# A change to a kernel

A Trainium2 kernel in raw Bass. Each change is traced through the code before it is run; then its result is given, and at the end why.

## The inputs

From the reference program:

~~~python
D_MODEL = 1024
BATCH = 1
SEQ = 2048
DEPTH = 1
CTX_LEN = 256
GRID_W = 64
W_LRU = D_MODEL // 2
W_POOL = D_MODEL // 4
W_CONF = D_MODEL // 4
W_MIX = W_LRU + W_POOL + W_CONF
LRU_HEADS = 8
LRU_HD = W_LRU // LRU_HEADS
LRU_CONV = 4
LRU_C = 8.0
POOL_WINDOWS = (2, 4, 8, 16)
POOL_GROUPS = len(POOL_WINDOWS)
POOL_GD = W_POOL // POOL_GROUPS
CONF_K = 31
IN_WIDTHS = (W_LRU, W_LRU, W_POOL, W_POOL, W_CONF, W_CONF, W_CONF)
N_IN = sum(IN_WIDTHS)
IN_SPLITS = tuple(int(v) for v in np.cumsum(IN_WIDTHS)[:-1])
EPS = 1e-6
LN_EPS = 1e-5
kernel_name = "hybrid_lru_pool_conformer_dit"
~~~

The reference program's inputs, by name, type and shape:

~~~text
x: float32 [1, 2048, 1024]
c: float32 [1, 1024]
ctx: float32 [1, 256, 1024]
c_ctx: float32 [1024]
w_mod: float32 [1, 1024, 3072]
b_mod: float32 [1, 3072]
g_pre: float32 [1, 1024]
w_in: float32 [1, 1024, 2304]
lru_conv_w: float32 [1, 4, 512]
lru_conv_b: float32 [1, 512]
lru_wa: float32 [1, 2, 8, 64, 64]
lru_ba: float32 [1, 2, 512]
lru_wx: float32 [1, 2, 8, 64, 64]
lru_bx: float32 [1, 2, 512]
lru_lambda: float32 [1, 2, 512]
pool_w: float32 [1, 4, 64, 64]
pool_scale: float32 [1, 256]
conf_dw: float32 [1, 31, 256]
conf_dw_b: float32 [1, 256]
conf_ln_g: float32 [1, 256]
conf_ln_b: float32 [1, 256]
conf_pw: float32 [1, 256, 256]
w_out: float32 [1, 1024, 1024]
g_post: float32 [1, 1024]
~~~

## The kernel

This version passes the check below. Parts that the changes do not touch are left out, as marked.

~~~python
import concourse.bass as bass
from concourse import mybir
from contextlib import ExitStack
P = 128
D = 1024
SEQ = 2048
CTX = 256
KD = D // P
CH = 512
NCH = SEQ // CH
TPC = CH // P
NT_IN = 18
# ... lines 13 to 16 left out
PH = 8
EPS = 1e-6
LN_EPS = 1e-5
PAR = {}
_n = 0
for _name, _w in (("c", 16), ("b_mod", 16), ("g_pre", 8), ("lru_ba", 8), ("lru_bx", 8), ("lam", 8),
                  ("conv_w", 16), ("conv_b", 4), ("pool_scale", 2), ("conf_dw", 2 * CONF_K),
                  ("conf_dw_b", 2), ("ln_g", 2), ("ln_b", 2), ("pool_edge", 32)):
    PAR[_name] = _n
    _n += _w
N_PAR = _n
ORDER = [0, 1, 12, 14, 13, 15, 2, 3, 8, 9, 4, 5, 6, 7, 10, 11, 16, 17]
UNITS = [(o, c) for c in range(NCH) for o in (0, 1)] + [(o, c) for o in range(2, NT_IN) for c in range(NCH)]
N_CU = N_LRU
def unit_of(tile, chunk):
    return N_CU + UNITS.index((ORDER.index(tile), chunk))
STEPS = N_LRU * (NCH + 1)
PIECES = ["ctx", 1, 0, NCH - 1, 2]
LAST_PIECE = [0, 3, 4, 4, 4]
LAST_USE = [0, 3, NCH, NCH, 3]
CONF_FIRST = 3
GATES_AFTER = [8 + 2 * min(q, CONF_FIRST) + 3 * max(q - CONF_FIRST, 0) for q in range(STEPS)]
CONF_JOBS = [(i, c) for i in (0, 1) for c in range(NCH)]
TAPS_IN_STEP = [13, 14, 17, 14, 13]
def tap_plan():
    taps = [(j, k) for j in range(len(CONF_JOBS)) for k in range(CONF_K)]
    plan = [[] for _ in range(STEPS)]
    for q in range(CONF_FIRST, STEPS):
        n = TAPS_IN_STEP[q % (NCH + 1)] if q + 1 < STEPS else len(taps)
        plan[q], taps = taps[:n], taps[n:]
    first = [min(q for q in range(STEPS) if (j, 0) in plan[q]) for j in range(len(CONF_JOBS))]
# ... lines 48 to 53 stand in the diff
def splits_before(q):
    t, s = divmod(q, NCH + 1)
    return (2 * NCH + 1) * t + (2 * s - 1 if s else 0)
def mixer_kernel(nc, x, ctx, par, w_mod, b_gate, g_post, w_in, gate_w, pool_w, conf_pw, w_out,
                 pos_row, pos_col, u_dram, uc_dram, cv_dram, y_dram, out):
    f32 = mybir.dt.float32
    f32r = mybir.dt.float32r
    ACT = mybir.ActivationFunctionType
    ALU = mybir.AluOpType
    es = ExitStack()
    with es:
        base = (nc.sbuf_base + 31) // 32 * 32
        end = nc.sbuf_usable_end
        def at(name, shape, off, dt=f32):
            return nc.alloc_sbuf_tensor_at(name, shape, dt, offset=off)
        class Area:
            def __init__(self, off, limit):
                self.off, self.limit = off, limit
            def take(self, name, shape, dt=f32):
                t = at(name, shape, self.off, dt)
                n = 4
                for v in shape[1:]:
                    n *= v
                self.off += (n + 31) // 32 * 32
                assert self.off <= self.limit, (name, self.off, self.limit)
                return t
        fixed = Area(base, end)
        x0 = fixed.off
        xTh = fixed.take("xTh", [P, KD, SEQ], f32r)
# ... lines 83 to 126 left out
        pv = a4.take("pv", [P, CH + 2 * PH])
        pa = a4.take("pa", [P, CH + 2 * PH])
        pb = a4.take("pb", [P, CH + 2 * PH])
        pdh = a4.take("pdh", [P, CH], f32r)
        pdl = a4.take("pdl", [P, CH], f32r)
        py = a4.take("py", [P, CH])
# ... lines 133 to 145 left out
        wg = at("wg", [P, KD, D], z1 + 32768)
        ab = Area(w0, r0)
        wor = ab.take("wor", [P, 2, D])
        yb = ab.take("yb", [P, 3, CH])
        gb = ab.take("gb", [P, 3, CH])
        crep = ab.take("crep", [P, KD, P])
# ... lines 152 to 173 left out
        bank = [es.enter_context(nc.psum_tensor(f"bank{i}", [P, CH], f32)) for i in range(8)]
# ... lines 175 to 178 left out
        junk = bank[2:4]
        lmu, lvar, lpo, pmb = bank[2], bank[3], bank[4:6], bank[6:8]
        ob = [bank[2:4], bank[4:6], bank[6:8]]
        gob = bank[0:2]
        def sem(name):
            return es.enter_context(nc.semaphore(name))
        s_par, s_id, s_posc = sem("params_in"), sem("ident_ready"), sem("poscol_in")
        s_wm = [sem(f"wmod_in{m}") for m in range(8)]
        s_mrow, s_modT = sem("mod_rows"), sem("mod_turned")
        s_cs, s_mod, s_sc, s_kl = sem("silu_c"), sem("mod_psum"), sem("scales_ready"), sem("lru_consts")
        s_xin = [sem(f"x_in{g}") for g in range(NCH + 1)]
        s_pr, s_pad, s_pcd = sem("posrow_in"), sem("posrow_added"), sem("poscol_added")
        s_sqh, s_ssum, s_el = sem("squares_half"), sem("square_sums"), sem("exp_lam")
        s_oss = sem("out_square_sum")
        s_sq, s_sd, s_xh = sem("squares"), sem("rms_root"), sem("xhat_ready")
        s_tp, s_f, s_hh, s_hl = sem("transposed"), sem("modulated"), sem("hT_hi"), sem("hT_lo")
        s_wr, s_whi, s_wlo = sem("w_raw_in"), sem("w_hi"), sem("w_lo")
        s_pu, s_ev = sem("unit_done"), sem("unit_evacuated")
        s_us = [sem(f"u_stored{b}") for b in range(2)]
        s_gz, s_gw, s_gwh, s_gwl = sem("gatew_zeroed"), sem("gatew_in"), sem("gatew_hi"), sem("gatew_lo")
        s_v, s_cv = [sem(f"v_in{b}") for b in range(2)], sem("convolved")
        s_sh, s_sl, s_pg, s_sig = sem("split_hi"), sem("split_lo"), sem("gates_done"), sem("sigmoids")
        s_aq, s_exp, s_m2, s_rt = sem("a_and_q"), sem("tanhs"), sem("one_minus_a2"), sem("roots")
        s_ix, s_st, s_ya, s_ys = sem("gated_input"), sem("scan_done"), sem("y_added"), sem("y_stored")
        s_cgs, s_ct = sem("conf_sigmoid"), sem("conf_taps")
        s_cl, s_cst = [sem(f"conf_in{b}") for b in range(2)], [sem(f"conf_stored{b}") for b in range(2)]
        s_dve = sem("dve_chain")
        s_pool = sem("pool_chain")
        s_tw, s_twz, s_twh, s_twl = sem("tailw_in"), sem("tailw_zero"), sem("tailw_hi"), sem("tailw_lo")
# ... lines 208 to 213 stand in the diff
        s_wg, s_cr, s_gmm, s_gbc, s_gpo = sem("wgate_in"), sem("c_repeated"), sem("gate_product"), sem("gate_row"), sem("gpost_in")
        s_yg = [sem(f"yg_in{b}") for b in range(3)]
        s_sg, s_z, s_zh, s_zl = sem("gate_silu"), sem("z_ready"), sem("z_hi"), sem("z_lo")
        s_om, s_osq, s_ort, s_ot = sem("out_product"), sem("out_squares"), sem("out_root"), sem("out_scaled")
        s_xr = [sem(f"xres_in{b}") for b in range(2)]
        s_xp, s_of = sem("xres_pos"), sem("out_final")
        s_out = [sem(f"out_stored{b}") for b in range(2)]
        s_p2c = sem("poscol2_in")
        block = es.enter_context(nc.Block())
        GROUPS = [("ctx", CTX // P)] + [(c, TPC) for c in range(NCH)]
        def tiles_before(g):
            return 0 if g == 0 else CTX // P + TPC * (g - 1)
        def group_cols(g):
            return (c3, c3 + CTX) if g == 0 else ((g - 1) * CH, g * CH)
        def rows(g, i, k0, k1):
            if g == 0:
                return cbuf[:, i, k0:k1, :]
            a = (g - 1) * CH + i * P
            return xg[:, k0:k1, a:a + P]
        def low_place(g, k):
            return hcl[:, k, :] if g == 0 else xTl[:, k, (g - 1) * CH:g * CH]
        def slices(ap):
            return ap.rearrange("p (k j) -> p k j", j=P)
        def early_w(t):
            if t < 2:
                return wh[:, t], wl[:, t]
            a = c3 + CTX + (t - 2) * P
            return xTh[:, :, a:a + P], ewl[:, t - 2]
        W_JOBS = [(t, early_w(t)) for t in range(4)] + [(ORDER[o], (wh[:, o % 2], wl[:, o % 2])) for o in range(2, NT_IN)]
        def w_slot_free(w):
            if w < 4:
                return 0
            o = w - 2 - 2
            return N_CU + max(n for n, (oo, c) in enumerate(UNITS) if oo == o) + 1
        def w_job_of(o):
            return o if o < 2 else o + 2
        def step_chunks(s):
            return (None, None) if s == 0 else (s - 1, NCH - s)
        def xc_piece(c):
            return xc[:, 0:CTX] if c is None or c == "ctx" else xc[:, CTX + c * CH:CTX + (c + 1) * CH]
        LN_JOBS = list(range(NCH))
# ... lines 255 to 270 stand in the diff
        STAGE5 = []
        for n, (c, i) in enumerate(TILES):
            STAGE5.append(("tile", n))
            if c + 1 < NCH:
                STAGE5 += [("item", (c + 1) * KD + m) for m in range(3 * i, min(3 * i + 3, KD))]
        @block.sync
        def _(sp):
            sp.dma_start(prm[:], par).then_inc(s_par, 16)
            def load_rows(g):
                src = ctx if g == 0 else x[(g - 1) * CH:g * CH, :]
                for i in range(GROUPS[g][1]):
                    sp.dma_start(rows(g, i, 0, KD), src[i * P:(i + 1) * P, :].rearrange("p (k j) -> p k j", j=P)).then_inc(s_xin[g], 16)
            def load_pos(g):
                if g >= 2:
                    sp.wait_ge(s_pad, TPC * (g - 1))
                sp.dma_start(posr[:], pos_row[g - 1]).then_inc(s_pr, 16)
            def load_w(w):
                if w >= 1:
                    sp.wait_ge(s_wlo, w)
                sp.dma_start(wraw[:], w_in[W_JOBS[w][0]]).then_inc(s_wr, 16)
            def store_out(n):
                sp.wait_ge(s_of, n + 1)
                sp.dma_start(out[n * P:(n + 1) * P, :], tout[:, n % 2, :]).then_inc(s_out[n % 2], 16)
            for m in range(8):
                sp.dma_start(wm[:, m], w_mod[m]).then_inc(s_wm[m], 16)
                if m == 0:
                    load_w(0)
                if m == 1:
                    load_rows(0)
                if m == 3:
                    load_w(1)
                if m == 5:
                    load_rows(1)
                    load_pos(1)
                    sp.dma_start(posc[:], pos_col).then_inc(s_posc, 16)
# ... lines 306 to 309 left out
            load_w(3)
            load_rows(4)
            load_pos(3)
            def store_u(U):
                sp.wait_ge(s_ev, U + 1)
                if U < N_CU:
                    dst, n = uc_dram[U], CTX
                else:
                    o, c = UNITS[U - N_CU]
                    dst, n = u_dram[ORDER[o], :, c * CH:(c + 1) * CH], CH
                sp.dma_start(dst, ustage[:, U % 2, 0:n]).then_inc(s_us[U % 2], 16)
            for U in range(N_CU):
                store_u(U)
            for n in range(GATES_AFTER[-1] + 1):
                if n == 0:
                    load_pos(4)
                if n == 3:
                    load_w(4)
                store_u(N_CU + n)
                if n % 4 == 2 and n >= 6:
                    load_w((n + 2) // 4 + 3)
            def load_item(n):
                c, k = ITEMS[n]
                if n >= 3:
                    sp.wait_ge(s_zl, n - 2)
                if c == 0 and k == 4:
                    sp.wait_ge(s_pys, 32)
                if c == 0 and k == 6:
                    sp.wait_ge(s_lys, 32)
# ... lines 339 to 344 stand in the diff
                    sp.wait_ge(s_wlo, len(W_JOBS))
# ... lines 346 to 359 stand in the diff
                        load_w((n + 2) // 4 + 3)
                if kind == "pmm":
                    i, c = POOL_JOBS[n]
                    sp.wait_ge(s_pye, n + 1)
                    sp.dma_start(y_dram[4 + i, :, c * CH:(c + 1) * CH], pyo[:]).then_inc(s_pys, 16)
                if kind == "pw":
                    sp.wait_ge(s_lye, 2 * n + 2)
                    for i in range(2):
                        sp.dma_start(y_dram[6 + i, :, n * CH:(n + 1) * CH], ly[:, i, :]).then_inc(s_lys, 16)
            sp.wait_ge(s_lye, 2 * NCH)
            sp.wait_ge(s_lys, 32 * NCH)
            sp.wait_ge(s_pys, 32 * NCH)
            sp.dma_start(gbc[:], b_gate.partition_broadcast(P)).then_inc(s_gpo, 16)
            sp.dma_start(gpo[:], g_post.partition_broadcast(P)).then_inc(s_gpo, 16)
            sp.dma_start(posc2[:], pos_col).then_inc(s_p2c, 16)
            for kind, n in STAGE5:
                if kind == "item":
                    load_item(n)
                else:
                    if n >= 2:
                        sp.wait_ge(s_of, n - 1)
                    sp.dma_start(xres[:, n % 2, :], x[n * P:(n + 1) * P, :]).then_inc(s_xr[n % 2], 16)
                    sp.dma_start(posr2[:, n % 2, :], pos_row[n // TPC, :, n % TPC, :]).then_inc(s_xr[n % 2], 16)
                    if n >= 1:
                        store_out(n - 1)
            store_out(len(TILES) - 1)
            for b in range(2):
                sp.wait_ge(s_out[b], 16 * len(TILES) // 2)
        @block.gpsimd
        def _(pool):
# ... lines 390 to 396 left out
            def add_rows(gi):
                pool.wait_ge(s_xin[gi], 16 * TPC)
                pool.wait_ge(s_pr, 16 * gi)
                for i in range(TPC):
                    r = rows(gi, i, 0, KD // 2)
                    g.tensor_tensor(out=r, in0=r, in1=slices(posr[:, i, :]), op=ALU.add).then_inc(s_pad, 1)
# ... lines 403 to 429 left out
            def load_v(p):
# ... lines 431 to 437 left out
                else:
                    a, b = max(c * CH - 2, 0), min((c + 1) * CH + 1, SEQ)
                    U = unit_of(V_LRU + t, NCH - 1)
# ... lines 441 to 444 left out
            def gate_w_hi(t):
# ... lines 446 to 450 left out
                for i, h in enumerate((slice(0, 64), slice(64, 128))):
# ... lines 452 to 472 left out
            def add_y(q):
# ... lines 474 to 476 left out
                for d, c in enumerate(step_chunks(s)):
                    pool.wait_ge(s_st, 2 * q + d + 1)
                    yc = yrow[:, c * CH:(c + 1) * CH]
                    g.tensor_tensor(out=yc, in0=yc, in1=Qb[:, d, :], op=ALU.add).then_inc(s_ya, 1)
# ... lines 481 to 483 left out
            def load_conf(j):
# ... lines 485 to 488 left out
                for tile in (V_CONF + i, GG_CONF + i):
                    U = unit_of(tile, min(c + 1, NCH - 1))
# ... lines 491 to 512 left out
                    gate_w_hi(t + 1)
                if s == 1:
                    load_v(here + 4)
                if q + 1 < STEPS:
                    split_hi(q + 1)
                if s == 2 and more:
                    load_gate_w(t + 1)
                    load_v(after)
                    load_v(after + 1)
                if s == NCH and more:
                    load_v(after + 2)
                gated_input(q)
                add_y(q)
                if s == NCH and more:
                    load_v(after + 3)
                for j in range(len(CONF_JOBS)):
                    if JOB_LOAD[j] == q:
                        load_conf(j)
                for j in range(len(CONF_JOBS)):
                    if JOB_LAST[j] == q:
                        store_conf(j)
            pool.wait_ge(s_ys, 64 * N_LRU)
            for b in range(2):
                pool.wait_ge(s_cst[b], 16 * len(CONF_JOBS) // 2)
            g.memset(pwr[:], 0.0).then_inc(s_twz, 1)
            g.memset(onesk[:], 1.0 / 256.0).then_inc(s_twz, 1)
            pool.wait_ge(s_twz, 1)
            for h in range(2):
                g.dma_start(pwr[64 * h:64 * h + 64, :, 64 * h:64 * h + 64], pool_w[h]).then_inc(s_tw, 16)
            g.dma_start(cwr[:], conf_pw).then_inc(s_tw, 16)
# ... lines 543 to 548 stand in the diff
                    pool.wait_ge(s_pd, n)
                U = unit_of(V_POOL + i, NCH - 1)
                for back in (0, 1):
                    pool.wait_ge(s_us[(U - back) % 2], 16 * ((U - back) // 2 + 1))
                a, b = max(c * CH - PH, 0), min((c + 1) * CH + PH, SEQ)
                off = a - (c * CH - PH)
                if c == 0:
                    g.memset(pv[:, 0:PH], 0.0).then_inc(s_pool, 1)
                if c == NCH - 1:
                    g.memset(pv[:, PH + CH:], 0.0).then_inc(s_pool, 1)
                g.dma_start(pv[:, off:off + b - a], u_dram[V_POOL + i, :, a:b]).then_inc(s_pvi, 16)
            def load_ln(n):
# ... lines 561 to 587 stand in the diff
                    pool.wait_ge(s_pmm, n)
                round_hi(pdh[:], py[:]).then_inc(s_pdh, 1)
            def ln_hi(n):
                for m in range(2):
                    pool.wait_ge(s_lsi, 2 * n + m + 1)
                    if n and m == 0:
                        pool.wait_ge(s_lpw, 2 * n)
                    round_hi(lsh[:, m, :], lr[:, n % 2, m, :]).then_inc(s_lhi, 1)
            def z_hi(n):
                c, k = ITEMS[n]
                pool.wait_ge(s_z, n + 1)
                if c >= 2 and k == 0:
                    pool.wait_ge(s_om, TPC * (c - 1))
                round_hi(zh[:, c % 2, k, :], yb[:, n % 3, :]).then_inc(s_zh, 1)
# ... lines 602 to 616 stand in the diff
                if kind == "item":
                    z_hi(n)
                else:
                    pool.wait_ge(s_xr[n % 2], 32 * (n // 2 + 1))
                    if n == 0:
                        pool.wait_ge(s_p2c, 16)
                    g.tensor_tensor(out=xres[:, n % 2, 0:CH], in0=xres[:, n % 2, 0:CH], in1=posr2[:, n % 2, :],
                                    op=ALU.add).then_inc(s_xp, 1)
                    g.tensor_tensor(out=xres[:, n % 2, CH:D], in0=xres[:, n % 2, CH:D], in1=posc2[:],
                                    op=ALU.add).then_inc(s_xp, 1)
        @block.scalar
        def _(act):
            a = nc.scalar
            act.wait_ge(s_par, 16)
            a.activation(cs, par_col("c", 0, 16), ACT.Silu).then_inc(s_cs, 1)
            a.activation(lt[:, 0:8], par_col("lam", 0, 8), ACT.Abs).then_inc(s_el, 1)
            act.wait_ge(s_el, 1)
            a.activation(lt[:, 8:16], lt[:, 0:8], ACT.Exp, scale=-1.0).then_inc(s_el, 1)
            def w_hi(w):
                act.wait_ge(s_wr, 16 * (w + 1))
                if w_slot_free(w):
                    act.wait_ge(s_pu, w_slot_free(w))
                if w in (2, 3):
                    act.wait_ge(s_mod, 8)
                a.activation(W_JOBS[w][1][0], wraw[:], ACT.Copy).then_inc(s_whi, 1)
            def squares(gi):
                for i in range(GROUPS[gi][1]):
                    T = tiles_before(gi) + i
                    if gi == 0:
# ... lines 646 to 771 left out
            def pool_evac(m):
                i, c = POOL_JOBS[m]
# ... lines 774 to 800 left out
            def out_weights_hi(k):
                act.wait_ge(s_wor[k % 2], 16 * (k // 2 + 1))
                if k == 0:
                    act.wait_ge(s_pu, N_CU + len(UNITS))
                a.activation(woh[:, k, :], wor[:, k % 2, :], ACT.Copy).then_inc(s_woh, 1)
# ... lines 806 to 808 left out
            for kind, m in TAIL:
                if kind == "unit":
                    unit_side(m)
                if kind == "mu":
                    ln_squares(m)
                if kind == "var":
                    ln_root(m)
                if kind == "swish":
                    ln_swish(m)
                if kind == "wo":
                    out_weights_hi(m)
                if kind == "item":
                    gate_silu(m)
                if kind == "pmm":
                    pool_evac(m)
                if kind == "pw":
                    conf_evac(m)
            for kind, m in STAGE5:
                if kind == "item":
# ... lines 828 to 841 left out
        def _(dve):
            v = nc.vector
            chain = [0]
            def link(ins):
                chain[0] += 1
                ins.then_inc(s_dve, 1)
                dve.wait_ge(s_dve, chain[0])
# ... lines 849 to 854 left out
            link(v.tensor_scalar(y2, e, 2.0, None, ALU.add))
            link(v.reciprocal(y2, y2))
            link(v.tensor_tensor(out=y, in0=e, in1=y2, op=ALU.mult))
            link(v.tensor_tensor(out=y2, in0=y, in1=y, op=ALU.mult))
            link(v.tensor_scalar(sr, y2, 1.0 / 21.0, 1.0 / 19.0, ALU.mult, ALU.add))
            for j in range(17, 0, -2):
                link(v.tensor_tensor(out=sr, in0=sr, in1=y2, op=ALU.mult))
                link(v.tensor_scalar(sr, sr, 1.0 / j, None, ALU.add))
            link(v.tensor_tensor(out=sr, in0=sr, in1=y, op=ALU.mult))
            link(v.tensor_scalar(y, par_col("lam", 0, 8), -1.0, 0.0, ALU.mult, ALU.max))
            link(stt(sr, sr, 2.0, y, ALU.mult, ALU.add))
            link(v.tensor_scalar(kp, sr, 8.0, None, ALU.mult))
            link(v.tensor_scalar(k2, sr, -16.0, None, ALU.mult))
# ... lines 868 to 872 left out
            def add_cols(gi):
                dve.wait_ge(s_xin[gi], 16 * TPC)
                dve.wait_ge(s_posc, 16)
                for i in range(TPC):
                    r = rows(gi, i, KD // 2, KD)
                    v.tensor_tensor(out=r, in0=r, in1=slices(posc[:]), op=ALU.add).then_inc(s_pcd, 1)
            def normalise(gi):
                n = GROUPS[gi][1]
                dve.wait_ge(s_sq, tiles_before(gi) + n)
                v.tensor_tensor(out=ssq[:, 0:n], in0=sq2[:, 0:2 * n:2], in1=sq2[:, 1:2 * n:2], op=ALU.add).then_inc(s_ssum, 1)
                dve.wait_ge(s_sd, gi + 1)
                link(v.reciprocal(rst[:, 4:4 + n], rst[:, 0:n]))
                for i in range(n):
                    r = rows(gi, i, 0, KD)
                    ins = v.tensor_scalar(r, r, rst[:, 4 + i:5 + i], None, ALU.mult)
                ins.then_inc(s_xh, 1)
# ... lines 889 to 899 left out
            def scales():
                dve.wait_ge(s_modT, 4)
                m = bank[0][:, 0:32].rearrange("p (m s) -> p s m", s=2)
                for s, off in ((0, mo), (1, mo + 16)):
                    link(stt(col(off, 8), m[:, s, 8:16], 1.0, par_col("b_mod", 8, 8), ALU.add, ALU.add))
                    link(v.tensor_tensor(out=col(off, 8), in0=col(off, 8), in1=par_col("g_pre", 0, 8), op=ALU.mult))
                    link(v.tensor_tensor(out=col(off + 8, 8), in0=m[:, s, 0:8], in1=par_col("b_mod", 0, 8), op=ALU.add))
# ... lines 907 to 932 left out
            def gate_w_lo(t):
                for i, h in enumerate((slice(0, 64), slice(64, 128))):
# ... lines 935 to 937 left out
            def conv(p):
# ... lines 939 to 943 left out
                if c in ("ctx", 0):
                    link(v.memset(vb[:, 0:2], 0.0))
                if c in ("ctx", NCH - 1):
                    link(v.memset(vb[:, 2 + n:3 + n], 0.0))
# ... lines 948 to 951 left out
                link(v.tensor_scalar(dst, vb[:, 0:n], w[0], par_col("conv_b", t), ALU.mult, ALU.add))
                link(stt(dst, vb[:, 1:1 + n], w[1], dst, ALU.mult, ALU.add))
                link(stt(dst, vb[:, 2:2 + n], w[2], dst, ALU.mult, ALU.add))
                stt(dst, vb[:, 3:3 + n], w[3], dst, ALU.mult, ALU.add).then_inc(s_cv, 1)
# ... lines 956 to 964 left out
            def one_minus_a2(q):
                n = CTX if q % (NCH + 1) == 0 else CH
                for d in range(2):
                    dve.wait_ge(s_exp, 2 * q + d + 1)
                    r = gr[q % 2][d][:, 0:n]
                    stt(r, Qb[:, d, 0:n], 1.0, r, ALU.add, ALU.mult).then_inc(s_m2, 1)
            def scans(q):
                t, s = divmod(q, NCH + 1)
                n = CTX if s == 0 else CH
                for d, c in enumerate(step_chunks(s)):
# ... lines 975 to 977 left out
                    link(v.tensor_tensor(out=I, in0=I, in1=gr[q % 2][d][:, 0:n], op=ALU.mult))
# ... lines 979 to 984 left out
                    A, B, O = Ab[:, d, 0:n], I, o
                    if d:
                        A, B, O = A[:, ::-1], B[:, ::-1], o[:, ::-1]
                    ins = v.tensor_tensor_scan(out=O, data0=A, data1=B, initial=0.0 if s == 0 else carry[:, d:d + 1],
                                               op0=ALU.mult, op1=ALU.add)
                    if s == NCH:
                        ins.then_inc(s_st, 1)
                    else:
                        link(ins)
# ... lines 994 to 996 left out
            def glu(j):
# ... lines 998 to 1002 left out
                link(v.tensor_tensor(out=cz[:, lo:hi], in0=cz[:, lo:hi], in1=cg[:, lo:hi], op=ALU.mult))
                if c == 0:
                    link(v.memset(cz[:, 0:HALO], 0.0))
                if c == NCH - 1:
                    link(v.memset(cz[:, CH + HALO:], 0.0))
            def tap(j, k):
# ... lines 1009 to 1013 left out
                if k == 0:
                    link(v.tensor_scalar(acc, cz[:, 0:CH], w, par_col("conf_dw_b", i), ALU.mult, ALU.add))
                elif k < CONF_K - 1:
                    link(stt(acc, cz[:, k:k + CH], w, acc, ALU.mult, ALU.add))
                else:
                    stt(acc, cz[:, k:k + CH], w, acc, ALU.mult, ALU.add).then_inc(s_ct, 1)
# ... lines 1020 to 1025 left out
                t, s = divmod(q, NCH + 1)
                here, after = (NCH + 1) * t, (NCH + 1) * (t + 1)
                if s == NCH and t + 1 < N_LRU:
                    gate_w_lo(t + 1)
                if s == 0:
                    conv(here + 2)
                    conv(here + 3)
                if s == 1:
                    conv(here + 4)
                if q + 1 < STEPS:
                    split_lo(q + 1)
                behind = min(TAPS_BEHIND, len(TAP_PLAN[q]))
                ahead = len(TAP_PLAN[q]) - behind
                for j, k in TAP_PLAN[q][:ahead]:
                    tap(j, k)
                one_minus_a2(q)
                for j, k in TAP_PLAN[q][ahead:]:
                    tap(j, k)
                scans(q)
                upto = GATES_AFTER[q + 1] if q + 1 < STEPS else GATES_AFTER[-1] + 1
                while done_w < len(W_JOBS) and 4 * (done_w - 3) < upto:
                    w_lo(done_w)
                    done_w += 1
                if s == NCH - 1 and t + 1 < N_LRU:
                    conv(after)
                if s == NCH and t + 1 < N_LRU:
                    conv(after + 1)
            dve.wait_ge(s_twh, 2)
            v.tensor_tensor(out=pwl[:], in0=pwr[:], in1=pwh[:].bitcast(f32), op=ALU.subtract).then_inc(s_twl, 1)
# ... lines 1055 to 1061 stand in the diff
                w_lo_, w_hi_ = (2, 4) if i == 0 else (8, 16)
                for h, w, src in ((slice(0, 64), w_lo_, pa), (slice(64, 128), w_hi_, pb)):
                    o = PH - w // 2
                    if c == 0:
                        link(v.tensor_tensor(out=src[h, o:o + 8], in0=src[h, o:o + 8],
                                             in1=prm[h, PAR["pool_edge"] + 16 * i:PAR["pool_edge"] + 16 * i + 8], op=ALU.mult))
                    if c == NCH - 1:
                        link(v.tensor_tensor(out=src[h, o + CH - 8:o + CH], in0=src[h, o + CH - 8:o + CH],
                                             in1=prm[h, PAR["pool_edge"] + 16 * i + 8:PAR["pool_edge"] + 16 * i + 16], op=ALU.mult))
                    ins = stt(py[h, :], src[h, o:o + CH], 1.0 / w, pv[h, PH:PH + CH], ALU.mult, ALU.subtract)
                ins.then_inc(s_pd, 1)
                dve.wait_ge(s_pdh, n + 1)
                v.tensor_tensor(out=pdl[:], in0=py[:], in1=pdh[:].bitcast(f32), op=ALU.subtract).then_inc(s_pdl, 1)
            def ln_centre(n):
                dve.wait_ge(s_mu, n + 1)
                for i in range(2):
                    v.tensor_tensor(out=lr[:, n % 2, i, :], in0=la[:, i, :], in1=lmu[:], op=ALU.subtract).then_inc(s_zc, 1)
            def ln_norm(n):
                dve.wait_ge(s_lsd, n + 1)
                link(v.reciprocal(lsd[:], lsd[:]))
                for i in range(2):
                    z = lr[:, n % 2, i, :]
                    v.tensor_tensor(out=z, in0=z, in1=lsd[:], op=ALU.mult).then_inc(s_lzn, 1)
            def ln_lo(n):
                for i in range(2):
                    dve.wait_ge(s_lhi, 2 * n + i + 1)
                    v.tensor_tensor(out=lsl[:, i, :], in0=lr[:, n % 2, i, :], in1=lsh[:, i, :].bitcast(f32),
                                    op=ALU.subtract).then_inc(s_llo, 1)
            def out_weights_lo(k):
                dve.wait_ge(s_woh, k + 1)
                v.tensor_tensor(out=wol[:, k, :], in0=wor[:, k % 2, :], in1=woh[:, k, :].bitcast(f32),
                                op=ALU.subtract).then_inc(s_wol, 1)
            def z_item(n):
# ... lines 1095 to 1098 left out
                if n == 0:
                    dve.wait_ge(s_gmm, 2)
# ... lines 1101 to 1103 left out
            for kind, n in TAIL:
                if kind == "pool":
                    pool_diff(n)
                if kind == "mu":
                    ln_centre(n)
                if kind == "var":
                    ln_norm(n)
                if kind == "swish":
# ... lines 1112 to 1115 left out
                if kind == "gate":
                    for b in range(2):
                        dve.wait_ge(s_us[b], 16 * (N_CU + len(UNITS)) // 2)
                    v.tensor_copy(crep[:], cs[:, 0:16:2].unsqueeze(2).to_broadcast([P, KD, P])).then_inc(s_cr, 1)
                if kind == "wo":
                    out_weights_lo(n)
                if kind == "item":
                    z_item(n)
            dve.wait_ge(s_gpo, 32)
            dve.wait_ge(s_gmm, 2)
            for h in range(2):
                hs = slice(h * CH, (h + 1) * CH)
                link(v.tensor_tensor(out=gbc[:, hs], in0=gbc[:, hs], in1=gob[h][:], op=ALU.add))
                link(v.tensor_tensor(out=gbc[:, hs], in0=gbc[:, hs], in1=gpo[:, hs], op=ALU.mult))
            for kind, n in STAGE5:
                if kind == "item":
                    z_item(n)
                else:
                    dve.wait_ge(s_osq, 2 * n + 2)
                    v.tensor_tensor(out=ssum, in0=ss2[:, 0:1], in1=ss2[:, 1:2], op=ALU.add).then_inc(s_oss, 1)
                    dve.wait_ge(s_ort, n + 1)
                    link(v.reciprocal(rr2, rs2))
                    if n >= 2:
                        dve.wait_ge(s_out[n % 2], 16 * (n // 2))
                    for h in range(2):
                        hs = slice(h * CH, (h + 1) * CH)
                        ins = stt(tout[:, n % 2, hs], ob[n % 3][h][:], rr2, gbc[:, hs], ALU.mult, ALU.mult)
                    ins.then_inc(s_ot, 1)
                    dve.wait_ge(s_ot, n + 1)
                    dve.wait_ge(s_xp, 2 * n + 2)
                    v.tensor_tensor(out=tout[:, n % 2, :], in0=tout[:, n % 2, :], in1=xres[:, n % 2, :],
                                    op=ALU.add).then_inc(s_of, 1)
        @block.tensor
        def _(pe):
            mm = nc.tensor.matmul
            def mm3(out, wh_, wl_, xh_, xl_, first, last):
                mm(out, wh_, xh_, start=first, stop=False)
                mm(out, wh_, xl_, start=False, stop=False)
                return mm(out, wl_, xh_, start=False, stop=last)
            pe.wait_ge(s_cs, 1)
            for m in range(8):
                pe.wait_ge(s_wm[m], 16)
                for k in range(KD):
                    ins = mm(bank[4 + m // 2][0:2, (m % 2) * 256:(m % 2) * 256 + 256], cs[:, 2 * k:2 * k + 2],
                             wm[:, m, k, :], start=(k == 0), stop=(k == KD - 1))
                ins.then_inc(s_mod, 1)
            pe.wait_ge(s_id, 2)
            for m in range(4):
                pe.wait_ge(s_mrow, m + 1)
                for j in range(4):
                    mt = 4 * m + j
                    ins = nc.tensor.transpose(bank[0][:, 2 * mt:2 * mt + 2], mrow[:, mt * P:(mt + 1) * P], ident[0:2, 0:2])
                ins.then_inc(s_modT, 1)
            def transposes(gi, ks=range(KD)):
# ... lines 1170 to 1172 left out
                for k in ks:
# ... lines 1174 to 1176 left out
                    for i in range(GROUPS[gi][1]):
                        ins = nc.tensor.transpose(tp[idx % 4][:, i * P:(i + 1) * P],
                                                  rows(gi, i, k, k + 1)[:, 0, :], ident[:])
                    ins.then_inc(s_tp, 1)
            def project(U, h, l, xh, xl, n):
                if U >= 2:
                    pe.wait_ge(s_ev, U - 1)
                for k in range(KD):
                    ins = mm3(pu[U % 2][:, 0:n], h[:, k, :], l[:, k, :], xh[:, k], xl[:, k], k == 0, k == KD - 1)
                ins.then_inc(s_pu, 1)
            def unit(n):
# ... lines 1188 to 1191 left out
                cols = slice(c * CH, (c + 1) * CH)
                project(N_CU + n, wh[:, o % 2], wl[:, o % 2], xTh[:, :, cols], xTl[:, :, cols], CH)
            def gates(q):
# ... lines 1195 to 1203 left out
                for m in range(4):
                    d = 0 if s == 0 else m // 2
                    b = gi_[m // 2] if m % 2 else gr[q % 2][m // 2]
                    ins = mm3(b[:, 0:n], gwh[:, m, :], gwl[:, m, :], sph[:, d, 0:n], spl[:, d, 0:n], True, True)
                ins.then_inc(s_pg, 1)
# ... lines 1209 to 1233 left out
            for kind, n in TAIL:
                if kind == "unit":
                    unit(n)
                if kind == "mu":
# ... lines 1238 to 1242 left out
                        pe.wait_ge(s_st, 2 * STEPS)
                    for i in range(2):
                        ins = mm(lmu[:], onesk[:], la[:, i, :], start=(i == 0), stop=(i == 1))
                    ins.then_inc(s_mu, 1)
                if kind == "var":
                    pe.wait_ge(s_lsq, 2 * n + 2)
                    if n:
                        pe.wait_ge(s_lsd, n)
                    for i in range(2):
                        ins = mm(lvar[:], onesk[:], lq[:, i, :], start=(i == 0), stop=(i == 1))
                    ins.then_inc(s_var, 1)
                if kind == "pw":
                    pe.wait_ge(s_twl, 2)
                    pe.wait_ge(s_llo, 2 * n + 2)
                    if n:
                        pe.wait_ge(s_lye, 2 * n)
                    for m in range(2):
                        for k in range(2):
                            ins = mm3(lpo[m][:], cwh[:, 2 * k + m, :], cwl[:, 2 * k + m, :], lsh[:, k, :], lsl[:, k, :],
                                      k == 0, k == 1)
                        ins.then_inc(s_lpw, 1)
                if kind == "pmm":
                    i, c = POOL_JOBS[n]
                    pe.wait_ge(s_twl, 2)
                    pe.wait_ge(s_pdl, n + 1)
                    if n >= 2:
                        pe.wait_ge(s_pye, n - 1)
                    mm3(pmb[n % 2][:], pwh[:, i, :], pwl[:, i, :], pdh[:], pdl[:], True, True).then_inc(s_pmm, 1)
                if kind == "gmm":
# ... lines 1272 to 1281 stand in the diff
            pe.wait_ge(s_pye, 2 * NCH)
            for n, (c, i) in enumerate(TILES):
                pe.wait_ge(s_zl, KD * (c + 1))
                if n >= 3:
                    pe.wait_ge(s_ot, n - 2)
                for h in range(2):
                    hs = slice(h * CH, (h + 1) * CH)
                    for k in range(KD):
                        zs = slice(i * P, (i + 1) * P)
                        ins = mm3(ob[n % 3][h][:], zh[:, c % 2, k, zs], zl[:, c % 2, k, zs], woh[:, k, hs], wol[:, k, hs],
                                  k == 0, k == KD - 1)
                ins.then_inc(s_om, 1)
def position_tables():
    import numpy as np
    q = D // 4
    omega = (np.float32(1.0) / (np.float32(10000.0) ** (np.arange(q, dtype=np.float32) / np.float32(q)))).astype(np.float32)
    def enc(p):
        ang = p.astype(np.float32)[:, None] * omega[None, :]
        return np.concatenate([np.sin(ang), np.cos(ang)], axis=-1).astype(np.float32)
    row = enc(np.arange(SEQ) // 64).reshape(NCH, TPC, P, D // 2).transpose(0, 2, 1, 3)
    return np.ascontiguousarray(row), enc(np.arange(P) % 64)
def pool_edges():
    import numpy as np
    e = np.ones((P, 2, 2, PH), np.float32)
    for i, h, w in ((0, 0, 2), (0, 1, 4), (1, 0, 8), (1, 1, 16)):
        for t in range(PH):
            e[64 * h:64 * h + 64, i, 0, t] = w / min(w, t + w // 2)
            back = PH - t
            e[64 * h:64 * h + 64, i, 1, t] = w / min(w, back + w // 2)
    return e.reshape(P, 32)
def kernel(**inputs):
# ... lines 1313 to 1328 left out
    pw = a["pool_w"][0].reshape(2, 2, 64, 64).transpose(1, 2, 0, 3)
    cw = a["conf_pw"][0].reshape(2, P, 2, P).transpose(1, 0, 2, 3).reshape(P, 4, P)
    pos_row, pos_col = position_tables()
    arrays = {
# ... lines 1333 to 1336 left out
        "gate_w": gw, "pool_w": pw, "conf_pw": cw, "w_out": a["w_out"][0],
# ... lines 1338 to 1342 left out
    for name, v in arrays.items():
        v = np.ascontiguousarray(v)
        feed[f"in_{name}"] = v
        args.append(nc.dram_tensor(f"in_{name}", v.shape, mb.dt.from_np(v.dtype), kind="ExternalInput").ap())
    for name, shape in (("u", (NT_IN, P, SEQ)), ("uc", (N_LRU, P, CTX)), ("cv", (2, P, SEQ)), ("y", (KD, P, SEQ))):
        args.append(nc.dram_tensor(f"scratch_{name}", shape, f32, kind="Internal").ap())
    args.append(nc.dram_tensor("out_0", (SEQ, D), f32, kind="ExternalOutput").ap())
# ... lines 1350 to 1352 left out
~~~

## The check

Each version is built for the chip and then run in the instruction-level simulator with its race detector on. The run must end, and the outputs must be finite and agree with the reference within bounds. A version can fail by a data race, a semaphore race, a deadlock, NaN or inf, wrong values, a read of memory that it has not written, or a refusal by the build. The simulator fills memory that was never written with NaN and refuses most reads of bytes that still belong to an earlier tile. The race detector takes semaphore waits and drains, with what follows from them, as order. Queue order serves between TensorE's matmuls and transposes, except in the row-tile case below; on another engine it does not order a compute instruction's write after an earlier compute instruction's read, whatever the distance. It also counts as data races, when nothing orders them, two engines on one PSUM bank and 32-partition quadrant, reads included; two matmuls from different row tiles of one tiling mode into one bank and quadrant; and two Pool instructions in which different Q7 cores both read or both write the same 16 partitions, the cores being counted from each operand's start partition. A wait on an engine's compute instruction covers its earlier compute instructions. Most reads of SBUF or PSUM bytes last written under another tensor's name are refused, padding included.

## Change 1, to the kernel above

~~~diff
--- before.py
+++ after.py
@@ -48,6 +48,7 @@
     last = [max(q for q in range(STEPS) if (j, CONF_K - 1) in plan[q]) for j in range(len(CONF_JOBS))]
     return plan, first, last
 TAPS_BEHIND = 5
+SIDE_BEHIND = ("mu", "pmm", "pw", "pool")
 TAP_PLAN, JOB_FIRST, JOB_LAST = tap_plan()
 JOB_LOAD = [CONF_FIRST - 1, CONF_FIRST] + [JOB_LAST[j - 2] + 1 for j in range(2, len(CONF_JOBS))]
 assert all(l < f for l, f in zip(JOB_LOAD, JOB_FIRST))
@@ -208,6 +209,7 @@
         s_la, s_mu, s_zc, s_lsq, s_var = sem("ln_in"), sem("ln_mean"), sem("ln_centred"), sem("ln_squares"), sem("ln_var")
         s_lsd, s_lzn, s_lsi, s_lhi, s_llo = sem("ln_root"), sem("ln_normed"), sem("ln_silu"), sem("ln_hi"), sem("ln_lo")
         s_lpw, s_lye, s_lys = sem("conf_product"), sem("conf_y"), sem("conf_y_stored")
+        s_pa = sem("pair_sums")
         s_pvi, s_psm, s_pd, s_pdh, s_pdl = sem("pool_in"), sem("pool_sums"), sem("pool_diff"), sem("pool_hi"), sem("pool_lo")
         s_pmm, s_pye, s_pys = sem("pool_product"), sem("pool_y"), sem("pool_y_stored")
         s_wor, s_woh, s_wol = [sem(f"wo_in{b}") for b in range(2)], sem("wo_hi"), sem("wo_lo")
@@ -255,16 +257,23 @@
         POOL_JOBS = [(i, c) for c in range(NCH) for i in (0, 1)]
         rest = [("unit", n) for n in range(GATES_AFTER[-1] + 1, len(UNITS))]
         TAIL, rest = rest[:-2], rest[-2:]
-        side = {1: ["gate"] + [("wo", k) for k in (0, 1, 2)], 2: [("wo", k) for k in (3, 4, 5)] + ["gmm"],
-                3: [("wo", 6), ("wo", 7)] + [("item", k) for k in range(4)], 4: [("item", k) for k in range(4, KD)]}
+        side = [("wo", k) for k in range(KD)]
+        side[3:3], side[6:6] = [("gmm", 0)], [("gmm", 1)]
+        side += [("item", k) for k in range(KD)]
         for c in range(NCH + 1):
             now, before = c < NCH, c > 0
-            steps = [("mu", c) if now else None, ("swish", c - 1) if before else None, ("pool", 2 * c) if now else None,
+            steps = [("mu", c) if now else None, ("swish", c - 1) if before else None,
+                     ("pmm", 2 * c - 1) if before else None, ("pool", 2 * c) if now else None,
                      rest.pop(0) if rest and now else None, ("var", c) if now else None, ("pw", c - 1) if before else None,
-                     ("pmm", 2 * c) if now else None, ("pool", 2 * c + 1) if now else None,
-                     rest.pop(0) if rest and now else None, ("pmm", 2 * c + 1) if now else None]
-            TAIL += [token for token in steps if token]
-            TAIL += [token if isinstance(token, tuple) else (token, 0) for token in side.get(c, [])]
+                     ("pool", 2 * c + 1) if now else None, ("pmm", 2 * c) if now else None,
+                     rest.pop(0) if rest and now else None]
+            if c == 1:
+                TAIL.append(("gate", 0))
+            for token in [token for token in steps if token]:
+                TAIL.append(token)
+                if c and side and token[0] in SIDE_BEHIND:
+                    TAIL.append(side.pop(0))
+        TAIL += side
         assert not rest
         ITEMS = [(c, k) for c in range(NCH) for k in range(KD)]
         TILES = [(c, i) for c in range(NCH) for i in range(TPC)]
@@ -339,6 +348,10 @@
                 sp.dma_start(yb[:, n % 3, :], y_dram[k, :, c * CH:(c + 1) * CH]).then_inc(s_yg[n % 3], 16)
                 gt = (G_LRU + k) if k < 4 else (G_POOL + k - 4) if k < 6 else (G_CONF + k - 6)
                 sp.dma_start(gb[:, n % 3, :], u_dram[gt, :, c * CH:(c + 1) * CH]).then_inc(s_yg[n % 3], 16)
+            def load_wo(k):
+                if k >= 2:
+                    sp.wait_ge(s_wol, k - 1)
+                sp.dma_start(wor[:, k % 2, :], w_out[k * P:(k + 1) * P, :]).then_inc(s_wor[k % 2], 16)
             for kind, n in TAIL:
                 if kind == "gate":
                     sp.wait_ge(s_pu, N_CU + len(UNITS))
@@ -346,14 +359,16 @@
                     sp.wait_ge(s_ys, 64 * N_LRU)
                     for b in range(2):
                         sp.wait_ge(s_us[b], 16 * (N_CU + len(UNITS)) // 2)
+                    load_wo(0)
+                    load_wo(1)
                     for m in range(4):
                         sp.dma_start(wg[:, :, m * 256:(m + 1) * 256], w_mod[8 + m]).then_inc(s_wg, 16)
-                if kind == "wo":
-                    if n >= 2:
-                        sp.wait_ge(s_wol, n - 1)
-                    sp.dma_start(wor[:, n % 2, :], w_out[n * P:(n + 1) * P, :]).then_inc(s_wor[n % 2], 16)
-                if kind == "item":
-                    load_item(n)
+                if kind == "wo" and n + 2 < KD:
+                    load_wo(n + 2)
+                if kind == "wo" and n + 3 >= KD:
+                    load_item(n + 3 - KD)
+                if kind == "item" and n + 3 < KD:
+                    load_item(n + 3)
                 if kind == "unit":
                     store_u(N_CU + n)
                     if n % 4 == 2 and (n + 2) // 4 + 3 < len(W_JOBS):
@@ -543,6 +558,7 @@
             pool.wait_ge(s_tw, 48)
             round_hi(pwh[:], pwr[:]).then_inc(s_twh, 1)
             round_hi(cwh[:], cwr[:]).then_inc(s_twh, 1)
+            W2 = CH + 2 * PH
             def load_pool(n):
                 i, c = POOL_JOBS[n]
                 if n:
@@ -561,27 +577,16 @@
                 if n:
                     pool.wait_ge(s_zc, 2 * n)
                 g.dma_start(la[:], cv_dram[:, :, n * CH:(n + 1) * CH].rearrange("i p n -> p i n")).then_inc(s_la, 16)
-            W2 = CH + 2 * PH
-            chain = [0]
-            def link(ins):
-                chain[0] += 1
-                ins.then_inc(s_pool, 1)
-                pool.wait_ge(s_pool, chain[0])
+            def zero_waits(n):
+                return sum((c == 0) + (c == NCH - 1) for i, c in POOL_JOBS[:n + 1])
             def pool_sums(n):
-                i, c = POOL_JOBS[n]
-                chain[0] += (c == 0) + (c == NCH - 1)
-                if chain[0]:
-                    pool.wait_ge(s_pool, chain[0])
+                pool.wait_ge(s_pool, zero_waits(n))
                 pool.wait_ge(s_pvi, 16 * (n + 1))
                 h = slice(64, 128)
-                add = ALU.add
-                link(g.tensor_tensor(out=pa[:, 0:W2 - 1], in0=pv[:, 0:W2 - 1], in1=pv[:, 1:W2], op=add))
-                if i == 0:
-                    g.tensor_tensor(out=pb[h, 0:W2 - 3], in0=pa[h, 0:W2 - 3], in1=pa[h, 2:W2 - 1], op=add).then_inc(s_psm, 1)
-                else:
-                    link(g.tensor_tensor(out=pb[:, 0:W2 - 3], in0=pa[:, 0:W2 - 3], in1=pa[:, 2:W2 - 1], op=add))
-                    link(g.tensor_tensor(out=pa[:, 0:W2 - 7], in0=pb[:, 0:W2 - 7], in1=pb[:, 4:W2 - 3], op=add))
-                    g.tensor_tensor(out=pb[h, 0:W2 - 15], in0=pa[h, 0:W2 - 15], in1=pa[h, 8:W2 - 7], op=add).then_inc(s_psm, 1)
+                g.tensor_tensor(out=pa[:, 0:W2 - 1], in0=pv[:, 0:W2 - 1], in1=pv[:, 1:W2], op=ALU.add).then_inc(s_pa, 1)
+                pool.wait_ge(s_pa, n // 2 + 1)
+                g.tensor_tensor(out=pb[h, 0:W2 - 3], in0=pa[h, 0:W2 - 3], in1=pa[h, 2:W2 - 1], op=ALU.add).then_inc(s_psm, 1)
+                pool.wait_ge(s_psm, n // 2 + 1)
             def pool_hi(n):
                 pool.wait_ge(s_pd, n + 1)
                 if n:
@@ -602,15 +607,16 @@
             load_ln(0)
             load_pool(0)
             for kind, n in TAIL:
+                if kind == "mu":
+                    pool_sums(2 * n)
+                    if n + 1 < NCH:
+                        load_ln(n + 1)
                 if kind == "pool":
-                    pool_sums(n)
                     pool_hi(n)
                     if n + 1 < len(POOL_JOBS):
                         load_pool(n + 1)
                 if kind == "swish":
                     ln_hi(n)
-                if kind == "var" and n + 1 < NCH:
-                    load_ln(n + 1)
                 if kind == "item":
                     z_hi(n)
             for kind, n in STAGE5:
@@ -1055,7 +1061,16 @@
             v.tensor_tensor(out=cwl[:], in0=cwr[:], in1=cwh[:].bitcast(f32), op=ALU.subtract).then_inc(s_twl, 1)
             def pool_diff(n):
                 i, c = POOL_JOBS[n]
-                dve.wait_ge(s_psm, n + 1)
+                if i == 0:
+                    dve.wait_ge(s_psm, n // 2 + 1)
+                else:
+                    W2, up, add = CH + 2 * PH, slice(64, 128), ALU.add
+                    dve.wait_ge(s_pool, sum((cc == 0) + (cc == NCH - 1) for ii, cc in POOL_JOBS[:n + 1]))
+                    dve.wait_ge(s_pvi, 16 * (n + 1))
+                    link(v.tensor_tensor(out=pa[:, 0:W2 - 1], in0=pv[:, 0:W2 - 1], in1=pv[:, 1:W2], op=add))
+                    link(v.tensor_tensor(out=pb[:, 0:W2 - 3], in0=pa[:, 0:W2 - 3], in1=pa[:, 2:W2 - 1], op=add))
+                    link(v.tensor_tensor(out=pa[:, 0:W2 - 7], in0=pb[:, 0:W2 - 7], in1=pb[:, 4:W2 - 3], op=add))
+                    link(v.tensor_tensor(out=pb[up, 0:W2 - 15], in0=pa[up, 0:W2 - 15], in1=pa[up, 8:W2 - 7], op=add))
                 if n:
                     dve.wait_ge(s_pdh, n)
                     dve.wait_ge(s_pdl, n)
@@ -1272,10 +1287,9 @@
                     pe.wait_ge(s_cr, 1)
                     pe.wait_ge(s_wg, 64)
                     pe.wait_ge(s_ev, N_CU + len(UNITS))
-                    for h in range(2):
-                        for k in range(KD):
-                            ins = mm(gob[h][:], crep[:, k, :], wg[:, k, h * CH:(h + 1) * CH], start=(k == 0), stop=(k == KD - 1))
-                        ins.then_inc(s_gmm, 1)
+                    for k in range(KD):
+                        ins = mm(gob[n][:], crep[:, k, :], wg[:, k, n * CH:(n + 1) * CH], start=(k == 0), stop=(k == KD - 1))
+                    ins.then_inc(s_gmm, 1)
             pe.wait_ge(s_wol, KD)
             pe.wait_ge(s_ev, N_CU + len(UNITS))
             pe.wait_ge(s_lye, 2 * NCH)
~~~

### Trace

**Step 1. Hunks in order.**
- `SIDE_BEHIND` names the tokens that pull a side job.
- `s_pa` is one new semaphore.
- TAIL is rebuilt: "pmm" 2c moves behind "pool" 2c+1, "pmm" 2c+1 moves into step c+1, "gate" goes to the start of step 1, gmm is split in two, and wo, gmm and items are spread out.
- sync: `load_wo` prefetches by two into `wor`; items are prefetched by three into `yb`/`gb`.
- gpsimd: `W2` moves; `link` goes; `pool_sums` covers even jobs only and runs at "mu"; `load_ln(n+1)` moves from "var" to "mu".
- vector: odd jobs compute `pa`/`pb` themselves.
- tensor: gmm n fills only `gob[n]`.

**Step 2. The new TAIL by hand.** `side` starts wo0..wo7. After `side[3:3]` it is wo0 wo1 wo2 gmm0 wo3 wo4 wo5...; `side[6:6]` puts gmm1 between wo4 and wo5. Eight items follow, 18 jobs in all.
- c=0: mu0, pool0, unit, var0, pool1, pmm0, unit. `rest` is now empty.
- c=1: gate, mu1 wo0, swish0, pmm1 wo1, pool2 wo2, var1, pw0 gmm0, pool3 wo3, pmm2 wo4.
- c=2: mu2 gmm1, swish1, pmm3 wo5, pool4 wo6, var2, pw1 wo7, pool5 item0, pmm4 item1.
- c=3: six more slots take items 2 to 7.
- c=4: swish3, pmm7, pw3.

Jobs pmm0 to pmm7 each appear once, and 6·3 = 18 slots use up all of `side`.

**Step 3. Does "pool" 2c+1 ahead of "pmm" 2c deadlock?** Pool's `pool_hi(1)` does `pool.wait_ge(s_pmm, 1)`, and that product stands later in TAIL. PE has nothing to do for "pool". It goes mu0, unit, var0, pmm0, and pmm0 needs `s_pdl` 1, from DVE's `pool_diff(0)`. DVE in `pool_diff(1)` increments `s_pd` and then waits `s_pdh` 2, which follows once PE delivers `s_pmm` 1. Middle trip, pmm4: PE needs `s_pdl` 5 from pool4, and `s_pye` 3 from ACT's evacuation of pmm2, in the previous step. PE's earlier pw1 needs `s_llo` 4 from swish1. None of these needs pool5. Last pair: pool7 waits `s_pmm` 7 from pmm6, likewise reachable. No cycle.

**Step 4. Even sums on Pool.** `pool_sums(2c)` at mu c needs `load_pool(2c)`, issued at pool token 2c-1, or before the loop for c=0. `zero_waits`: job 0 gives 1, jobs 1 to 5 give 2, job 6 gives 3, job 7 gives 4. The memsets in `load_pool` are now the only printed increments of `s_pool` in the tail, and the old `chain` also started from zero there. The values match.

The second add works on partitions 64 to 127, so Q7 cores other than the writers of `pa` there may read it. The Trainium skill's GPSIMD reference says program order does not order the cores. `pool.wait_ge(s_pa, n // 2 + 1)` stands between: 1, 2, 3, 4 for jobs 0, 2, 4, 6. A wait on `s_psm` follows the second add. The semaphore closes this.

**Step 5. Can `pool_sums(2c)` overwrite `pa`/`pb` still read by DVE?** For c=1, `load_pool(2)` did `pool.wait_ge(s_pd, n)` with n=2, and `s_pd` 2 comes from the last stt of `pool_diff(1)`, covering the earlier DVE links. Job 6 likewise has `s_pd` 6.

**Step 6. Odd sums on DVE.** In `pool_diff(1)` the first link writes `pa`. Pool's reads and writes of job 0 are behind `s_psm` 1, waited in `pool_diff(0)`. The DVE stts of job 0 that read `pa` and `pb` have no link, and queue order alone would not serve. After them DVE ran `dve.wait_ge(s_pdh, n + 1)`, and Pool's `pool_hi(0)` raises `s_pdh` only after `s_pd` 1. That orders the reads before the new write.

`pv`: DVE waits `s_pool` 2 and `s_pvi` 32. Job 7 waits `s_pool` 4 and `s_pvi` 128. Pool reuses `pv` only after `s_pd` n+1. In even jobs DVE reads `pv` with no `s_pvi` wait, but `s_psm` came after Pool waited for it. Loads on `s_pvi` never overlap, since each waits for the preceding `s_pd`.

The four links have a wait after each. Widths: 527, 525, 521, 513; the 16-window reads `pb[64:128, 0:512]`, the 8-window `pa[0:64, 4:516]`. Both are written. Inputs of each tensor_tensor start in one quadrant, 0 or 64, so the two-quadrant hang does not arise.

**Step 7. `load_ln` earlier.** At mu0 Pool waits `s_zc` 2, from DVE's `ln_centre(0)` at mu0. PE's mu reads `la` before `s_mu`, and `ln_centre` waits `s_mu`, so `s_zc` covers both readers. Nothing DVE or PE does before mu n needs Pool past `pool_sums(2n)`. The printed waits agree; part of PE's mu branch is left out.

**Step 8. Gate and `wor`.** All units stand before "gate". SP waits `s_pu`, `s_wlo`, `s_ys` and `s_us` before `load_wo(0)`, `load_wo(1)` and `wg`. At wo0 `load_wo(2)` waits `s_wol` 1, so slot 0 has been read by DVE, and by ACT through `s_woh`. At wo5 `load_wo(7)` waits `s_wol` 6. ACT's wo k wait, `16 * (k // 2 + 1)`, has its load two tokens earlier. Each slot has its own semaphore and one load in flight.

**Step 9. Items.** wo5, wo6, wo7 load items 0, 1, 2; item0 to item4 load 3 to 7; STAGE5 starts at 8. `load_item(3)` waits `s_zl` 1, from item0. `load_item(4)` at item1 waits `s_pys` 32, with pmm0 and pmm1 stored. `load_item(6)` at item3 waits `s_lys` 32, with pw0 stored. Could a third store help fill 32? That depends on ACT's reuse waits for `pyo` and `ly`, whose lines are left out. `z_item(0)` waits `s_gmm` 2, and gmm1 precedes item0.

Items now run beside pools 6 and 7. Whether `zh`/`zl` alias pool buffers lies in left-out placement lines; the names suggest the z area shared with `wg`, but that is not shown.

**Step 10. PSUM.** gmm0 and gmm1 write banks 0 and 1 after `s_ev` of all units; each group starts its own bank. LN uses 2 to 5, pool 6 and 7. Bank 6 is rewritten by pmm2 only after `s_pye` 1. DVE reads `gob` only after `s_gmm` 2.

**Step 11. Weighing.** No fault appears in the printed lines. The riskiest new access is DVE's write of `pa` in odd jobs over its own unlinked reads, closed by `dve.wait_ge(s_pdh, n + 1)`. The remaining doubt is aliasing and hidden waits around the earlier items. The forecast is a pass.

Verdict before the run: it passes the check (chance of passing: 86 in 100).

### Result

The version passed the check.

## Why change 1 passed

A near version failed with a data race:

~~~text
RaceCondition: Serialization hazard (Pool instruction with Q7 core 0 reading SBUF partitions 64-79 then Pool instruction with Q7 core 4 reading SBUF partitions 64-79): the earlier instruction is Pool instruction #249 and engine Pool is only synchronized with Pool instructions through #248 when the current instruction issues; two Q7 cores both reading, or both writing, the same 16 SBUF partitions at the same time can corrupt data and hang the Pool engine (seen on trn2 hardware). Make the Pool engine wait for the earlier instruction's completion before it issues the current one.
Earlier instruction:
[cut]
~~~

From that version to this one:

~~~diff
--- before.py
+++ after.py
@@ -587,4 +587,5 @@
                 pool.wait_ge(s_pa, n // 2 + 1)
                 g.tensor_tensor(out=pb[h, 0:W2 - 3], in0=pa[h, 0:W2 - 3], in1=pa[h, 2:W2 - 1], op=ALU.add).then_inc(s_psm, 1)
+                pool.wait_ge(s_psm, n // 2 + 1)
             def pool_hi(n):
                 pool.wait_ge(s_pd, n + 1)
~~~

The fragile place is the even job's second Pool add, `out=pb[h, 0:W2 - 3]` with `h = slice(64, 128)`. The Q7 cores are counted from the operand's start partition, so core 0 reads 64-79 there. A following Pool instruction on all 128 partitions has core 4 read the same 64-79. The message states the rule: the Pool engine must wait for the earlier completion before issuing the later instruction. `pool.wait_ge(s_psm, n // 2 + 1)` after the add does this.

The near version lacks exactly that line. Its message, Pool #249 with core 0 and then core 4 on partitions 64-79, synchronized only through #248, fits this add. The later instruction is likely the `round_hi` of `ln_hi(0)`: at mu1 Pool runs `pool_sums(2)`, then at swish0 waits only `s_lsi`, which does not depend on `s_psm` 2. The message's printed part does not name it, and the body of `round_hi` is left out.

In the earlier kernel `pool_sums(n)` was followed at once by `pool_hi(n)`. Its `pool.wait_ge(s_pd, n + 1)` implied the add was complete, because DVE had waited `s_psm`. Moving the sums to "mu" puts `ln_hi` in between. The first add is covered by the wait on `s_pa`.

On a chip. No chip run of this version is shown, and a pass in the simulator leaves that open.

The trace in hindsight. Step 4 came nearest: it noted that the second add works on partitions 64 to 127 and that a wait on `s_psm` follows. It tested only core 4's write of `pa` against core 0's read. It did not follow the next Pool instruction reading the same 16 partitions, and step 11 ranked the DVE write of `pa` as riskiest instead. So the real risk was closed in passing, not by argument.

The recount holds: 18 side jobs, zero waits 1, 2, 3, 4, `s_pa` 1 to 4, widths 527, 525, 521, 513.

Steps 7 and 9 rested partly on left-out lines. The pass settles, for the checker, the doubts in step 9 on buffer aliasing and on the reuse waits for `pyo` and `ly`.

To carry over. When Pool work that starts at a partition other than 0 moves away from the wait that used to follow it, find the next Pool instruction in the new order. Check that a wait covers the earlier one wherever different Q7 cores, counted from each operand's start, both read or both write the same 16 partitions.
